# A change to a kernel

A Trainium2 kernel in raw Bass. Each change is traced through the code before it is run; then its result is given, and at the end why.

## The inputs

From the reference program:

~~~python
D_MODEL = 2048
BATCH = 1
SEQ = 256
DEPTH = 1
DEC_BATCH = 1
DEC_SEQ = 32
PAST_LEN = 256
CHUNK = 64
Q_BLOCK = 128
ROPE_THETA = 500000.0
EPS = 1e-6
A_HEADS = 8
A_KV_HEADS = 2
A_HEAD_DIM = 128
A_ROT = A_HEAD_DIM // 4
A_WIDTH = A_HEADS * A_HEAD_DIM
IDX_HEADS = 16
IDX_DIM = 64
IDX_ROT = IDX_DIM // 4
TOPK_MAX = 256
B_HEADS = 8
Q_LORA = 512
KV_LORA = 512
NOPE_DIM = 128
ROPE_DIM = 64
V_DIM = 128
B_WIDTH = B_HEADS * V_DIM
SPLIT_SIZES = (A_WIDTH, A_KV_HEADS * A_HEAD_DIM, A_KV_HEADS * A_HEAD_DIM, A_WIDTH,
               IDX_HEADS * IDX_DIM, IDX_DIM, IDX_HEADS,
               Q_LORA, KV_LORA, ROPE_DIM, B_WIDTH, 2 * D_MODEL)
PROJ_WIDTH = sum(SPLIT_SIZES)
kernel_name = 'dsa_mla_gated_hybrid_stream_step'
_drawn_inputs = setup_inputs
def setup_inputs(seed: int = 0) -> dict:
    key = jax.random.key(seed)
    ks = jax.random.split(key, 20)
    f32 = jnp.float32
    nrm = lambda k, shape, s: jax.random.normal(k, shape, f32) * s
    return {
        'x_prompt': nrm(ks[0], (BATCH, SEQ, D_MODEL), 1.0),
        'x_sample': nrm(ks[1], (DEC_BATCH, DEC_SEQ, D_MODEL), 1.0),
        'cache_a_k': nrm(ks[2], (DEPTH, DEC_BATCH, PAST_LEN, A_KV_HEADS, A_HEAD_DIM), 1.0),
        'cache_a_v': nrm(ks[3], (DEPTH, DEC_BATCH, PAST_LEN, A_KV_HEADS, A_HEAD_DIM), 1.0),
        'cache_idx_k': nrm(ks[4], (DEPTH, DEC_BATCH, PAST_LEN, IDX_DIM), 1.0),
        'cache_mla_ckv': nrm(ks[5], (DEPTH, DEC_BATCH, PAST_LEN, KV_LORA), 1.0),
        'cache_mla_krope': nrm(ks[6], (DEPTH, DEC_BATCH, PAST_LEN, ROPE_DIM), 1.0),
        'norm_g': 1.0 + nrm(ks[7], (DEPTH, D_MODEL), 0.01),
        'w_in': nrm(ks[8], (DEPTH, D_MODEL, PROJ_WIDTH), D_MODEL ** -0.5),
        'w_uq': nrm(ks[9], (DEPTH, Q_LORA, B_HEADS, NOPE_DIM + ROPE_DIM), Q_LORA ** -0.5),
        'q_norm_g': 1.0 + nrm(ks[10], (DEPTH, Q_LORA), 0.01),
        'kv_norm_g': 1.0 + nrm(ks[11], (DEPTH, KV_LORA), 0.01),
        'w_uk': nrm(ks[12], (DEPTH, KV_LORA, B_HEADS, NOPE_DIM), KV_LORA ** -0.5),
        'w_uv': nrm(ks[13], (DEPTH, KV_LORA, B_HEADS, V_DIM), KV_LORA ** -0.5),
        'w_o_a': nrm(ks[14], (DEPTH, A_WIDTH, D_MODEL), A_WIDTH ** -0.5),
        'w_o_b': nrm(ks[15], (DEPTH, B_WIDTH, D_MODEL), B_WIDTH ** -0.5),
        'w_out': nrm(ks[16], (DEPTH, D_MODEL, D_MODEL), D_MODEL ** -0.5),
        'final_g': 1.0 + nrm(ks[17], (D_MODEL,), 0.01),
    }
def setup_inputs(seed=0):
    import zlib
    import numpy as np
    out = dict(_drawn_inputs(seed))
    spreads = {}
    factors = {'cache_mla_krope': 3.687,
     'norm_g': 5.558,
     'q_norm_g': 8.0,
     'kv_norm_g': 5.511,
     'final_g': 5.651}
    for name, (base, spread) in spreads.items():
        noise = np.random.default_rng([zlib.crc32(name.encode()), seed]).standard_normal(out[name].shape)
        drawn = base * np.exp(spread * noise) if base else spread * noise
        out[name] = __import__('jax').numpy.asarray(drawn.astype(out[name].dtype))
    for name, factor in factors.items():
        out[name] = (out[name] * factor).astype(out[name].dtype)
    return out
~~~

## The kernel

This version passes the check below. Parts that the changes do not touch are left out, as marked.

~~~python
from contextlib import ExitStack
import numpy as np
import concourse.bass as bass
from concourse import mybir
F32 = mybir.dt.float32
F32R = mybir.dt.float32r
ALU = mybir.AluOpType
ACT = mybir.ActivationFunctionType
AX_X = mybir.AxisListType.X
P = 128
D_MODEL = 2048
SEQ, DEC, PAST = 256, 32, 256
NTOK = DEC + SEQ
NKEY = PAST + NTOK
# ... lines 15 to 17 left out
A_HEADS, A_KV, A_DIM = 8, 2, 128
GRP = A_HEADS // A_KV
IDX_HEADS, IDX_DIM = 16, 64
B_HEADS, NOPE, ROPE = 8, 128, 64
LORA = 512
KD = D_MODEL // P
KL = LORA // P
KH = KD // 2
# ... lines 26 to 28 left out
TAKEN = -3e38
A_SCALE = A_DIM ** -0.5
B_SCALE = (NOPE + ROPE) ** -0.5
COL_AQ, COL_AK, COL_AV, COL_AGATE, COL_IQ, COL_IK, COL_IW, COL_CQ, COL_CKV, COL_KR, COL_BGATE, COL_MG, PROJ = (
    0, 1024, 1280, 1536, 2560, 3584, 3648, 3664, 4176, 4688, 4752, 5776, 9872)
# ... lines 34 to 53 stand in the diff
    def add(self, ins):
        ins.then_inc(self.sem, 1)
# ... lines 56 to 60 left out
        self.it, self.per, self.start = it, per, self.n
    def leave(self, turns):
        assert self.n - self.start == self.per, (self.n - self.start, self.per)
        self.n, self.it = self.start + self.per * turns, None
def attention_units():
# ... lines 66 to 68 left out
        units += [("A", kind, h) for h in range(GRP * g, GRP * g + GRP) for kind in (1, 2)]
    for g in range(2):
# ... lines 71 to 76 stand in the diff
KEY_TILES = [[(0, P, 0), (P, P, 1), (2 * P, DEC, 2)], [(0, P, 3)], [(0, P, 3), (P, P, 4)]]
V_TILES = [0, P, NEW, PROMPT, PROMPT + P]
# ... lines 79 to 83 left out
def hybrid_layer(nc, d):
# ... lines 85 to 94 left out
    with ctx:
        def sem(name):
            return ctx.enter_context(nc.semaphore(name))
        def at(name, shape, offset, dtype=F32):
            t = nc.alloc_sbuf_tensor_at(name, shape, dtype, offset=offset)
            end = offset + 4 * int(np.prod(shape[1:]))
            assert end <= nc.sbuf_usable_end, (name, end)
            return t, end
        def row(start, *parts):
            made = []
            for name, shape, *dtype in parts:
                t, start = at(name, shape, start, *dtype)
# ... lines 107 to 160 stand in the diff
        raw_landed = [sem(f"raw_landed{i}") for i in range(RAW)]
        hi_done, lo_done, step_done = sem("hi_done"), sem("lo_done"), sem("step_done")
        pair_read, stage_used = sem("pair_read"), sem("stage_used")
        x_landed = [sem(f"x_landed{i}") for i in range(3)]
        consts_landed, past_landed, va_landed = sem("consts_landed"), sem("past_landed"), sem("va_landed")
        ckv_past_landed, res_landed, fg_landed = sem("ckv_past_landed"), sem("res_landed"), sem("fg_landed")
# ... lines 167 to 170 left out
        idx_ready, relu_done, idx_added = sem("idx_ready"), sem("relu_done"), sem("idx_added")
        lora_copied, sq_done, sumsq_ready, lat_var_done, lat_root_done, lat_normed = (
            sem(n) for n in ("lora_copied", "sq_done", "sumsq_ready", "lat_var_done", "lat_root_done", "lat_normed"))
# ... lines 174 to 179 stand in the diff
        pt_ready, pt_copied, o_ready, o_copied = (sem(n) for n in ("pt_ready", "pt_copied", "o_ready", "o_copied"))
        bias_done = sem("bias_done")
        uq_ready, uq_copied, q_roped = sem("uq_ready"), sem("uq_copied"), sem("q_roped")
        uk_ready, uk_copied, uv_ready, uv_copied = (sem(n) for n in ("uk_ready", "uk_copied", "uv_ready", "uv_copied"))
        gate_copied, gate_used, mg_exp, mg_done = (sem(n) for n in ("gate_copied", "gate_used", "mg_exp", "mg_done"))
        y_ready, y_read, m_done = sem("y_ready"), sem("y_read"), sem("m_done")
        hT_copied, ht_ready, h_added, h_squared, h_ready = (
# ... lines 187 to 189 left out
        kv_out, ckv_out, y_out = sem("kv_out"), sem("ckv_out"), sem("y_out")
        block = ctx.enter_context(nc.Block())
        def landed(step, it=0):
            return 16 * (step // RAW + 1) + (16 if step % RAW < 2 else 0) + 16 * it
        @block.sync
        def _(sp):
# ... lines 196 to 203 left out
            def load_w_in(group, turns, col):
                with sp.Fori(0, turns) as it:
                    for j in range(4):
                        load(steps_of(group) + j, w_in[:, KH * (j % 2):KH * (j % 2) + KH,
                                                       bass.ds(it * 512 + (col + 256 * (j // 2)), 256)], it)
            for half in range(2):
                dst = raw[:, half, :].rearrange("p (k n) -> p k n", k=KH)
                for m, col in enumerate((COL_IK, COL_KR)):
                    sp.dma_start(dst[:, :, m * P:(m + 1) * P],
                                 w_in[:, KH * half:KH * half + KH, col:col + P]).then_inc(raw_landed[half], 16)
            for j in range(8):
                col = COL_IQ + 256 * (j // 2)
# ... lines 216 to 228 stand in the diff
                for j in range(4):
                    w = (w_oa, w_ob)[j % 2]
                    load(STEP_Y + j, w[:, :, bass.ds(it * 512 + 256 * (j // 2), 256)], it)
            with sp.Fori(0, 4) as it:
# ... lines 233 to 240 stand in the diff
        @block.gpsimd
        def _(pool):
            pool.memset(ones[:], 1.0).then_inc(ones_set, 1)
# ... lines 244 to 278 left out
        def _(pe):
            def three(out, hi, lo, x_h, x_l, first, last):
                nc.tensor.matmul(out, hi, x_h, start=first, stop=False)
                nc.tensor.matmul(out, hi, x_l, start=False, stop=False)
                return nc.tensor.matmul(out, lo, x_h, start=False, stop=last)
# ... lines 284 to 298 stand in the diff
                for half in range(2):
                    half_group(steps_of(group) + half, group, half, x_hi, x_lo, it)
            def w_in_groups(group, turns):
                with pe.Fori(0, turns) as it:
                    for j in range(2):
                        w_in_group(group + j, it)
# ... lines 305 to 344 left out
            for u, (tt, heads) in enumerate(IDX_UNITS):
# ... lines 346 to 348 left out
                for i, h in enumerate(heads):
                    last = nc.tensor.matmul(ps[0:n, 4 + u % 4, i * nk:(i + 1) * nk], iq_t[:, h // 2, t0:t0 + n],
                                            ik_t[:, h % 2, k0:k0 + nk], start=True, stop=True)
                last.then_inc(idx_ready, 1)
# ... lines 353 to 358 stand in the diff
                    last = nc.tensor.matmul(ps[:, 4 + b, 0:NTOK], ones[:], sq_z[:, b, k, :],
                                            start=k == 0, stop=k == KL - 1)
                last.then_inc(sumsq_ready, 1)
            pe.wait_ge(ckv_past_landed, 16)
            for b in range(2):
                for k in range(2):
                    for t in range(2):
# ... lines 366 to 373 stand in the diff
                last.then_inc(tok_ready, 1)
# ... lines 375 to 389 left out
            def turn_probs(u):
# ... lines 391 to 396 stand in the diff
            def values(u):
# ... lines 398 to 400 left out
                    pe.wait_ge(o_copied, u)
# ... lines 402 to 407 stand in the diff
                            v = vb[0:nk, t, hh * P:(hh + 1) * P]
# ... lines 409 to 412 left out
                        last = nc.tensor.matmul(ps[:, 7, width * i:width * (i + 1)], v,
# ... lines 414 to 422 stand in the diff
                    if u > first:
# ... lines 424 to 433 stand in the diff
                hi, lo = weights(step, KL)
                for i in range(3):
# ... lines 436 to 438 left out
                    for k in range(KL):
                        cols = slice(i * P, (i + 1) * P)
# ... lines 441 to 463 left out
            for n in range(10):
# ... lines 465 to 479 left out
                if w == 4:
                    pe.wait_ge(uv_ready, n + 1)
                    pe.sem_inc(step_done, 1)
# ... lines 483 to 490 stand in the diff
                if isinstance(it, int) and group == 0:
                    pe.wait_ge(pair_read, G_END)
                else:
                    pe.wait_ge(y_read, 2 * group + b - 1 + 4 * it)
                hi, lo = weights(step, KH)
                for m in range(2):
                    for k in range(KH):
                        cols = slice(m * P, (m + 1) * P)
# ... lines 499 to 506 stand in the diff
                    branch_out(STEP_Y + j, j // 2, j % 2, it)
            def out_group(j, it=0):
                for half in range(2):
                    step = STEP_OUT + 2 * j + half
# ... lines 511 to 534 left out
        def _(act):
            def split_hi(step, it=0):
                act.wait_ge(raw_landed[step % RAW], landed(step, it))
                if step >= 2:
                    act.wait_ge(step_done, step - 1 + RAW * it)
                n = 1536 if STEP_UQ <= step < STEP_UK else 2048
                nc.scalar.copy(w_hi[:, step % 2, 0:n], raw[:, step % RAW, 0:n]).then_inc(hi_done, 1)
            def group_ready(group, it=0):
                act.wait_ge(step_done, steps_of(group) + 2 + RAW * it)
# ... lines 544 to 599 left out
            for u, (tt, heads) in enumerate(IDX_UNITS):
# ... lines 601 to 603 left out
                n, width = TOK[tt][1], KEYS[tt][1] * len(heads)
# ... lines 605 to 611 stand in the diff
                nc.scalar.copy(lat_tiles[:, 2 * (g - G_CQ):2 * (g - G_CQ) + 2, :], pair(g)).then_inc(pair_read, 1)
# ... lines 613 to 616 left out
            for b in range(2):
# ... lines 618 to 620 left out
                nc.scalar.copy(ckv_hi[:, 2 * b:2 * b + 2, 0:PAST],
# ... lines 622 to 631 stand in the diff
            def exponentials(u):
                branch, kind, _ = UNITS[u]
                nk = KEYS[kind][1]
# ... lines 635 to 640 stand in the diff
                                     accum_out=sum_p[:, u % 2:u % 2 + 1]).then_inc(p_ready, 1)
            def copy_turned(u):
                act.wait_ge(pt_ready, u + 1)
# ... lines 644 to 649 stand in the diff
                if full < len(tiles):
# ... lines 651 to 663 stand in the diff
                split_hi(STEP_UQ + 2 + j)
                for i in range(3):
# ... lines 666 to 674 left out
            for h in range(B_HEADS):
                act.wait_ge(uk_ready, h + 1)
                nc.scalar.copy(kb_t[:, h, :].rearrange("p (a t) -> p a t", a=2),
                               ps[:, 2 * (h % 2):2 * (h % 2) + 2, 0:NKEY // 2]).then_inc(uk_copied, 1)
# ... lines 679 to 686 stand in the diff
            def merge_exp(group, it=0):
                group_ready(group, it)
                gate_stage_free(group, it)
                nc.scalar.activation(gate_e[:, group % 2, :, :], pair(group), ACT.Exp,
                                     scale=-1.0).then_inc(pair_read, 1)
            for half in range(2):
# ... lines 693 to 699 stand in the diff
                    merge_exp(G_MG + j - 1, it)
# ... lines 701 to 725 left out
            def to_h_stage(j):
# ... lines 727 to 729 left out
                nc.scalar.copy(h_stage[:, j % 2, :, :], pair(j)).then_inc(hT_copied, 1)
            def squares(j):
                act.wait_ge(h_added, j + 1)
# ... lines 733 to 739 stand in the diff
            act.wait_ge(m_done, 8)
# ... lines 741 to 748 left out
            squares(6)
# ... lines 750 to 755 stand in the diff
            def settled(ins):
                dve.wait_ge(dve_self, own.add(ins))
            def split_lo(step, it=0):
                dve.wait_ge(hi_done, step + 1 + RAW * it)
                n = 1536 if STEP_UQ <= step < STEP_UK else 2048
                nc.vector.tensor_tensor(w_lo[:, step % 2, 0:n], raw[:, step % RAW, 0:n],
                                        w_hi[:, step % 2, 0:n].bitcast(F32), ALU.subtract).then_inc(lo_done, 1)
            def refine(r, v, t):
                settled(nc.vector.tensor_tensor(t, r, r, ALU.mult))
                settled(nc.vector.tensor_tensor(t, t, v, ALU.mult))
                settled(nc.vector.tensor_scalar(t, t, -0.5, 1.5, ALU.mult, ALU.add))
                settled(nc.vector.tensor_tensor(r, r, t, ALU.mult))
            nc.vector.memset(ss[:], 1.0).then_inc(ss_cleared, 1)
            dve.wait_ge(ss_done, 3)
# ... lines 770 to 776 stand in the diff
            split_lo(0)
# ... lines 778 to 836 left out
            for u, (tt, heads) in enumerate(IDX_UNITS):
                dve.wait_ge(relu_done, u + 1)
                n, nk = TOK[tt][1], KEYS[tt][1]
                for i, h in enumerate(heads):
# ... lines 841 to 845 left out
                    else:
                        ins = nc.vector.scalar_tensor_tensor(out=s, in0=r, scalar=w, in1=s, op0=ALU.mult, op1=ALU.add)
# ... lines 848 to 858 left out
            def selection(tt):
                n, nk = TOK[tt][1], KEYS[tt][1]
                w = work[0:n, tt, 0:nk]
                settled(nc.vector.tensor_tensor(w, w, score[0:n, tt, 0:nk], ALU.not_equal))
# ... lines 863 to 869 stand in the diff
                    take_eight(tt, r)
# ... lines 871 to 878 left out
            for b in range(2):
                dve.wait_ge(past_lat_hi, b + 1)
                cols = slice(2 * b, 2 * b + 2)
                nc.vector.tensor_tensor(ckv_lo[:, cols, 0:PAST], ps[:, 6 + b, :].rearrange("p (k t) -> p k t", k=2),
                                        ckv_hi[:, cols, 0:PAST].bitcast(F32), ALU.subtract).then_inc(past_lat_lo, 1)
# ... lines 884 to 889 stand in the diff
                                                   scalar=lora_g[:, b, k:k + 1], in1=lat_r[:, b, :], op0=ALU.mult,
                                                   op1=ALU.mult).then_inc(lat_normed, 1)
            dve.wait_ge(lat_normed, 2 * KL)
            dve.wait_ge(lat_hi, 1)
            nc.vector.tensor_tensor(cq_lo[:], lora_z[:, 0, :, :], cq_hi[:].bitcast(F32), ALU.subtract).then_inc(lat_lo, 1)
# ... lines 895 to 900 stand in the diff
                dve.wait_ge(scores_ready, u + 1)
                if branch == "A":
                    nc.vector.tensor_tensor_reduce(out=masked[:, i, 0:nk], in0=ps[:, bank, 0:nk], in1=work[:, kind, 0:nk],
                                                   scale=1.0, scalar=TAKEN, op0=ALU.add, op1=ALU.max,
# ... lines 905 to 910 left out
                nc.vector.tensor_scalar(neg_mx[:, i:i + 1], mx[:, i:i + 1], -(A_SCALE if branch == "A" else B_SCALE),
# ... lines 912 to 917 stand in the diff
                                        ALU.mult).then_inc(pn_ready, 1)
            def copy_out(u):
                branch, kind, h = UNITS[u]
                t0, n = TOK[kind]
# ... lines 922 to 925 left out
                                                ps[:, 7, 0:P].rearrange("p (h t) -> p h t", h=4))
# ... lines 927 to 942 stand in the diff
            shape = [P, 4, NTOK]
# ... lines 944 to 949 left out
            dve.wait_ge(ckv_out, 48)
            for n in range(10):
                dve.wait_ge(uv_ready, n + 1)
# ... lines 953 to 977 stand in the diff
            def gated(group, it=0):
                dve.wait_ge(pair_read, group + 1 + 2 * it)
# ... lines 980 to 1030 left out
            split_lo(STEP_OUT)
            merge_b(7)
# ... lines 1033 to 1063 stand in the diff
    for kind, (width, rot) in enumerate(((A_DIM, A_DIM // 4), (IDX_DIM, IDX_DIM // 4), (ROPE, ROPE))):
        half = rot // 2
# ... lines 1066 to 1105 left out
~~~

## The check

Each version is built for the chip and then run in the instruction-level simulator with its race detector on. The run must end, and the outputs must be finite and agree with the reference within bounds. A version can fail by a data race, a semaphore race, a deadlock, NaN or inf, wrong values, a read of memory that it has not written, or a refusal by the build. The simulator fills memory that was never written with NaN and refuses most reads of bytes that still belong to an earlier tile. The race detector takes semaphore waits and drains, with what follows from them, as order. Queue order serves between TensorE's matmuls and transposes, except in the row-tile case below; on another engine it does not order a compute instruction's write after an earlier compute instruction's read, whatever the distance. It also counts as data races, when nothing orders them, two engines on one PSUM bank and 32-partition quadrant, reads included; two matmuls from different row tiles of one tiling mode into one bank and quadrant; and two Pool instructions in which different Q7 cores both read or both write the same 16 partitions, the cores being counted from each operand's start partition. A wait on an engine's compute instruction covers its earlier compute instructions. Most reads of SBUF or PSUM bytes last written under another tensor's name are refused, padding included.

## Change 1, to the kernel above

~~~diff
--- before.py
+++ after.py
@@ -34,20 +34,25 @@
 TOK = [(0, DEC), (DEC, P), (DEC + P, P)]
 NEW = PAST
 PROMPT = PAST + DEC
+DVE_LAST, ACT_LAST = (1, 0), 2
 RAW = 4
-G_SMALL, G_IQ, G_AQ, G_AK, G_AV, G_CQ, G_MG, G_GATE, G_END = 0, 1, 5, 9, 10, 11, 15, 31, 39
+G_SMALL, G_IQ, G_AQ, G_AK, G_AV, G_CQ, G_FILL_A, G_FILL_B, G_MG, G_GATE, G_END = 0, 1, 5, 9, 10, 11, 15, 19, 23, 31, 39
 STEP_CQ = 2 * G_CQ
-STEP_UQ = 2 * G_MG
+STEP_FILL_A = 2 * G_FILL_A
+STEP_UQ = 2 * G_FILL_B
 STEP_UK = STEP_UQ + 4
 STEP_UV = STEP_UK + 2
-STEP_MG = STEP_UV + 2
-STEP_GATE = STEP_MG + 32
+STEP_FILL_B = STEP_UV + 2
+LATE = STEP_FILL_B - STEP_UQ
+STEP_MG = STEP_FILL_B + 8
+STEP_GATE = STEP_MG + 16
 STEP_Y = STEP_GATE + 16
 STEP_OUT = STEP_Y + 16
-STEP_END = STEP_OUT + 16
-LATE = STEP_MG - STEP_UQ
 def steps_of(group):
-    return 2 * group + (LATE if group >= G_MG else 0)
+    return 2 * group + (LATE if group >= G_FILL_B else 0)
+def merge_tile(group):
+    return {G_FILL_A: 8, G_FILL_B: 0, G_MG: 16}[max(g for g in (G_FILL_A, G_FILL_B, G_MG) if g <= group)] \
+        + 2 * (group - max(g for g in (G_FILL_A, G_FILL_B, G_MG) if g <= group))
 class Tally:
     def __init__(self, sem):
         self.sem, self.n, self.it, self.per = sem, 0, None, 0
@@ -71,6 +76,10 @@
         units.append(("B", 0, g))
         units += [("B", kind, h) for h in range(4 * g, 4 * g + 4) for kind in (1, 2)]
     return units
+PIECES = 16
+def pieces(turn, turns, filled):
+    left = PIECES - filled
+    return range(filled + turn * left // turns, filled + (turn + 1) * left // turns) if turn >= 0 else ()
 UNITS = attention_units()
 N_A = sum(u[0] == "A" for u in UNITS)
 KEYS = [(0, PAST + DEC), (PROMPT, P), (PROMPT, 2 * P)]
@@ -107,54 +116,60 @@
                 start = -(-start // 32) * 32
                 made.append(t)
             return (*made, start)
-        (x_hi, x_lo, raw, w_hi, w_lo, ident, ones, rope_tab, norm_g, lora_g, ss, var, root, rstd, newton,
+        (x_hi, x_lo, raw, w_hi, w_lo, ident, ones, rope_tab, norm_g, lora_g, ss, var, root, rstd,
          mx, neg_mx, sum_p, inv_p, o_base) = row(
             -(-nc.sbuf_base // 64) * 64,
             ("x_hi", [P, KD, NTOK], F32R), ("x_lo", [P, KD, NTOK], F32R), ("raw", [P, RAW, 2048]),
             ("w_hi", [P, 2, 2048], F32R), ("w_lo", [P, 2, 2048], F32R), ("ident_sb", [P, P]), ("ones", [P, P]),
             ("rope_sb", [P, 6, NTOK]), ("norm_g_sb", [P, KD]), ("lora_g", [P, 2, KL]), ("ss", [P, 4]),
-            ("var", [P, 4]), ("root", [P, 4]), ("rstd", [P, 4]), ("newton", [P, 4]), ("mx", [P, 2]),
+            ("var", [P, 4]), ("root", [P, 4]), ("rstd", [P, 4]), ("mx", [P, 2]),
             ("neg_mx", [P, 2]), ("sum_p", [P, 2]), ("inv_p", [P, 2]))
         o_t, arena = at("o_t", [P, 16, NTOK], o_base)
         sq_z, lat_var, lat_r, lat_t, _ = row(
             o_base, ("sq_z", [P, 2, KL, NTOK]), ("lat_var", [P, 2, NTOK]), ("lat_r", [P, 2, NTOK]),
             ("lat_t", [P, 2, NTOK]))
-        final_g, h_stage, h_sq, h_ss, _ = row(
-            o_base, ("final_g_sb", [P, D_MODEL]), ("h_stage", [P, 2, 2, NTOK]), ("h_sq", [P, 256]),
-            ("h_ss", [P, 3, 8]))
-        kr_t, probs, masked, probs_t, r1 = row(
-            arena, ("kr_t", [P, 2, NKEY]), ("probs", [P, 2, PAST + DEC]), ("masked", [P, 2, PAST + DEC]),
-            ("probs_t", [P, 2, 3, P]))
-        ckv_past, score, s_end = row(arena + 8 * NKEY, ("ckv_past", [P, 2, LORA]), ("score", [P, 3, PAST + DEC]))
-        assert s_end <= r1
-        (aq_t, ka_t, va_past, kv_tok, work, iw_tok, top8, ik_tok, kr_tok, r4) = row(
-            r1, ("aq_t", [P, 8, NTOK]), ("ka_t", [P, A_KV, NKEY]), ("va_past", [P, 2, 256]),
-            ("kv_tok", [P, 3, 512]), ("work", [P, 3, PAST + DEC]),
+        og_lo, _ = at("og_lo", [P, 16, NTOK], o_base, F32R)
+        at_x = arena + 8 * NKEY
+        at_f = at_x + 18432
+        at_y = at_f + 32 * NTOK
+        at_v = at_y + 32 * NTOK + 32 * NKEY + 16 * NTOK
+        kr_t, _ = at("kr_t", [P, 2, NKEY], arena)
+        x_tok, _ = at("x_tok", [P, 3, D_MODEL], at_y)
+        x_sq, _ = at("x_sq", [P, 2, D_MODEL], at_x)
+        probs_a, masked, probs_ta, aq_t, ka_t, va_past, kv_tok, work, at_l = row(
+            at_y, ("probs_a", [P, 2, PAST + DEC]), ("masked", [P, 2, PAST + DEC]), ("probs_ta", [P, 2, 3, P]),
+            ("aq_t", [P, 8, NTOK]), ("ka_t", [P, A_KV, NKEY]), ("va_past", [P, 2, 256]), ("kv_tok", [P, 3, 512]),
+            ("work", [P, 3, PAST + DEC]))
+        cq_hi, cq_lo, ckv_tok, iw_tok, top8, ik_tok, kr_tok, _ = row(
+            at_l, ("cq_hi", [P, KL, NTOK], F32R), ("cq_lo", [P, KL, NTOK], F32R), ("ckv_tok", [P, 3, LORA]),
             ("iw_tok", [P, 3, IDX_HEADS]), ("top8", [P, 2, 8]), ("ik_tok", [P, 3, P]), ("kr_tok", [P, 3, ROPE]))
-        iq_t, r5 = at("iq_t", [P, 8, NTOK], r4)
-        lora_z, _ = at("lora_z", [P, 2, KL, NTOK], r4)
-        (z_stage, z_shuf, z_cos, ik_t, ik_z, kr_swap, relu_ring, k_past, idx_past, kr_past, _) = row(
-            r5, ("z_stage", [P, 2, 2, NTOK]), ("z_shuf", [P, 2, NTOK]), ("z_cos", [P, 2, NTOK]),
-            ("ik_t", [P, 2, NKEY]), ("ik_z", [P, NTOK]), ("kr_swap", [P, NTOK]), ("relu_ring", [P, 4, 512]),
-            ("k_past", [P, 2, 256]), ("idx_past", [P, 2, 2 * IDX_DIM]), ("kr_past", [P, 2, 2 * ROPE]))
-        cq_hi, cq_lo, ckv_tok, r6 = row(
-            r5, ("cq_hi", [P, KL, NTOK], F32R), ("cq_lo", [P, KL, NTOK], F32R), ("ckv_tok", [P, 3, LORA]))
-        qr_z, vb, v_end = row(r4, ("qr_z", [P, 4, NTOK]), ("vb", [P, 5, 1024]))
+        ckv_past, score, s_end = row(at_y, ("ckv_past", [P, 2, LORA]), ("score", [P, 3, PAST + DEC]))
+        relu_ring, _ = at("relu_ring", [P, 4, 512], at_l)
+        k_past, idx_past, kr_past, _ = row(
+            at_l + 32 * NTOK, ("k_past", [P, 2, 256]), ("idx_past", [P, 2, 2 * IDX_DIM]), ("kr_past", [P, 2, 2 * ROPE]))
+        iq_t, _ = at("iq_t", [P, 8, NTOK], at_f)
+        lora_z, _ = at("lora_z", [P, 2, KL, NTOK], at_f)
+        z_stage, z_shuf, z_cos, ik_t, ik_z, kr_swap, _ = row(
+            at_x, ("z_stage", [P, 2, 2, NTOK]), ("z_shuf", [P, 2, NTOK]), ("z_cos", [P, 2, NTOK]),
+            ("ik_t", [P, 2, NKEY]), ("ik_z", [P, NTOK]), ("kr_swap", [P, NTOK]))
+        ckv_hi, ckv_lo, _ = row(at_x, ("ckv_hi", [P, KL, NKEY], F32R), ("ckv_lo", [P, KL, NKEY], F32R))
+        probs_b, probs_tb, p_end = row(at_x, ("probs_b", [P, 2, PAST + DEC]), ("probs_tb", [P, 2, 3, P]))
+        assert p_end <= at_f - 32 * NTOK
+        qn_t, kb_t, qr_z, v_start = row(
+            at_y, ("qn_t", [P, 8, NTOK]), ("kb_t", [P, B_HEADS, NKEY]), ("qr_z", [P, 4, NTOK]))
+        assert v_start == at_v
         qr_t = qr_z
-        qr_swap, _ = at("qr_swap", [P, 4, NTOK], r4 + 16 * NTOK)
-        ckv_hi, ckv_lo, _ = row(
-            max(r6, v_end), ("ckv_hi", [P, KL, NKEY], F32R), ("ckv_lo", [P, KL, NKEY], F32R))
-        qn_t, kb_t, b1 = row(r1, ("qn_t", [P, 8, NTOK]), ("kb_t", [P, B_HEADS, NKEY]))
-        assert b1 <= r4
-        merge_g, og_hi, og_lo, gate_e, gate_x, _ = row(
-            arena, ("merge_g", [P, 32, NTOK]), ("og_hi", [P, 16, NTOK], F32R), ("og_lo", [P, 16, NTOK], F32R),
-            ("gate_e", [P, 2, 2, NTOK]), ("gate_x", [P, 2, 2, NTOK]))
-        y_a, _ = at("y_a", [P, 2, NTOK], o_base)
-        y_b, _ = at("y_b", [P, 2, NTOK], o_base + 8 * NTOK)
+        vb, _ = at("vb", [P, 5, 1024], at_v)
+        qr_swap, _ = at("qr_swap", [P, 4, NTOK], at_l + 32 * NTOK)
+        merge_g, _ = at("merge_g", [P, 32, NTOK], at_f - 32 * NTOK)
+        og_hi, gate_e, gate_x, y_a, y_b, _ = row(
+            at_y + 64 * NTOK, ("og_hi", [P, 16, NTOK], F32R), ("gate_e", [P, 2, 2, NTOK]),
+            ("gate_x", [P, 2, 2, NTOK]), ("y_a", [P, 2, NTOK]), ("y_b", [P, 2, NTOK]))
         m_hi, m_lo = x_hi, x_lo
-        x_tok, _ = at("x_tok", [P, 3, D_MODEL], r1)
-        x_sq, _ = at("x_sq", [P, 2, D_MODEL], r4)
-        h_tok, _ = at("h_tok", [P, 3, D_MODEL], arena)
+        h_tok, _ = at("h_tok", [P, 3, D_MODEL], at_f - 32 * NTOK)
+        final_g, h_stage, h_sum, h_sq, h_ss, _ = row(
+            at_y + 64 * NTOK, ("final_g_sb", [P, D_MODEL]), ("h_stage", [P, 2, 2, NTOK]),
+            ("h_sum", [P, 2, 3, 256]), ("h_sq", [P, 256]), ("h_ss", [P, 3, 8]))
         ps = ctx.enter_context(nc.psum_tensor("ps", [P, 8, 512], F32))
         def pair(n):
             return ps[:, 2 * (n % 2):2 * (n % 2) + 2, 0:NTOK]
@@ -174,6 +189,7 @@
         lat_hi, lat_lo, past_lat_ready, past_lat_hi, past_lat_lo, tok_ready, tok_copied = (
             sem(n) for n in ("lat_hi", "lat_lo", "past_lat_ready", "past_lat_hi", "past_lat_lo", "tok_ready",
                              "tok_copied"))
+        h_weighted, h_rstd, h_ready_act = sem("h_weighted"), sem("h_rstd"), sem("h_ready_act")
         ones_set, ss_cleared, h_cleared = sem("ones_set"), sem("ss_cleared"), sem("h_cleared")
         scores_ready, scores_read, neg_ready, p_ready, pn_ready = (
             sem(n) for n in ("scores_ready", "scores_read", "neg_ready", "p_ready", "pn_ready"))
@@ -216,13 +232,15 @@
                 load(steps_of(G_IQ) + j, w_in[:, KH * (j % 2):KH * (j % 2) + KH, col:col + 256])
             load_w_in(G_AQ, 3, COL_AQ)
             load_w_in(G_CQ, 2, COL_CQ)
+            load_w_in(G_FILL_A, 2, COL_MG + P * merge_tile(G_FILL_A))
             for j in range(4):
                 load(STEP_UQ + j, w_uq[:, :, 384 * j:384 * j + 384], part=slice(0, 4 * 384))
             for j in range(2):
                 load(STEP_UK + j, w_uk[:, :, 512 * j:512 * j + 512])
             for j in range(2):
                 load(STEP_UV + j, w_uv[:, :, 512 * j:512 * j + 512])
-            load_w_in(G_MG, 8, COL_MG)
+            load_w_in(G_FILL_B, 2, COL_MG + P * merge_tile(G_FILL_B))
+            load_w_in(G_MG, 4, COL_MG + P * merge_tile(G_MG))
             load_w_in(G_GATE, 2, COL_AGATE)
             load_w_in(G_GATE + 4, 2, COL_BGATE)
             with sp.Fori(0, 4) as it:
@@ -233,8 +251,12 @@
                 for j in range(4):
                     load(STEP_OUT + j, w_out[:, KH * (j % 2):KH * (j % 2) + KH,
                                              bass.ds(it * 512 + 256 * (j // 2), 256)], it)
-            for tt, (t0, n) in enumerate(TOK):
-                sp.wait_ge(h_ready, tt + 1)
+            for i, tt in enumerate((*DVE_LAST, ACT_LAST)):
+                (t0, n) = TOK[tt]
+                if tt == ACT_LAST:
+                    sp.wait_ge(h_ready_act, 1)
+                else:
+                    sp.wait_ge(h_ready, i + 1)
                 dst = d["y_sample"] if tt == 0 else d["y_prompt"][t0 - DEC:t0 - DEC + n, :]
                 sp.dma_start(dst, h_tok[0:n, tt, :]).then_inc(y_out, 16)
             sp.wait_ge(y_out, 48)
@@ -284,15 +306,26 @@
             def weights(step, k):
                 cols = 1536 if STEP_UQ <= step < STEP_UK else 2048
                 return [w[:, step % 2, 0:cols].rearrange("p (k n) -> p k n", k=k) for w in (w_hi, w_lo)]
+            def half_tile(step, group, half, m, x_h, x_l):
+                hi, lo = weights(step, KH)
+                cols = slice(m * P, (m + 1) * P)
+                for k in range(KH):
+                    last = three(pair(group)[:, m, :], hi[:, k, cols], lo[:, k, cols], x_h[:, KH * half + k, :],
+                                 x_l[:, KH * half + k, :], half == 0 and k == 0, half == 1 and k == KH - 1)
+                return last
             def half_group(step, group, half, x_h, x_l, it=0):
                 pe.wait_ge(lo_done, step + 1 + RAW * it)
-                hi, lo = weights(step, KH)
-                for m in range(2):
-                    for k in range(KH):
-                        cols = slice(m * P, (m + 1) * P)
-                        last = three(pair(group)[:, m, :], hi[:, k, cols], lo[:, k, cols], x_h[:, KH * half + k, :],
-                                     x_l[:, KH * half + k, :], half == 0 and k == 0, half == 1 and k == KH - 1)
-                last.then_inc(step_done, 1)
+                half_tile(step, group, half, 0, x_h, x_l)
+                half_tile(step, group, half, 1, x_h, x_l).then_inc(step_done, 1)
+            def fill(first_group, i):
+                group, half, m = first_group + i // 4, i // 2 % 2, i % 2
+                if i % 4 == 0:
+                    pe.wait_ge(pair_read, group - 1)
+                if m == 0:
+                    pe.wait_ge(lo_done, steps_of(group) + half + 1)
+                last = half_tile(steps_of(group) + half, group, half, m, x_hi, x_lo)
+                if m == 1:
+                    last.then_inc(step_done, 1)
             def w_in_group(group, it=0):
                 if group >= 2:
                     pe.wait_ge(pair_read, group - 1 + 2 * it)
@@ -353,6 +386,7 @@
             w_in_groups(G_CQ, 2)
             pe.wait_ge(ones_set, 1)
             pe.wait_ge(relu_done, len(IDX_UNITS))
+            fill(G_FILL_A, 0)
             for b in range(2):
                 pe.wait_ge(sq_done, b + 1)
                 for k in range(KL):
@@ -366,8 +400,10 @@
                         last = nc.tensor.transpose(ps[:, 6 + b, (2 * k + t) * P:(2 * k + t + 1) * P],
                                                    ckv_past[:, t, (2 * b + k) * P:(2 * b + k + 1) * P], ident[:])
                 last.then_inc(past_lat_ready, 1)
+            for i in range(1, 4):
+                fill(G_FILL_A, i)
             pe.wait_ge(lat_normed, 2 * KL)
-            pe.wait_ge(past_lat_lo, 1)
+            pe.wait_ge(past_lat_lo, 2)
             for tt, (t0, n) in enumerate(TOK):
                 for k in range(KL):
                     last = nc.tensor.transpose(ps[0:n, 4 + tt, k * P:(k + 1) * P], lora_z[:, 1, k, t0:t0 + n], ident[:])
@@ -391,6 +427,7 @@
                 pe.wait_ge(pn_ready, u + 1)
                 if u >= 1:
                     pe.wait_ge(pt_copied, u)
+                probs = (probs_a, probs_b)[u >= N_A]
                 for j, (off, nk, _) in enumerate(KEY_TILES[UNITS[u][1]]):
                     last = nc.tensor.transpose(ps[0:nk, 6, j * P:(j + 1) * P], probs[:, u % 2, off:off + nk], ident[:])
                 last.then_inc(pt_ready, 1)
@@ -402,6 +439,7 @@
                 tiles = KEY_TILES[kind]
                 heads = range(4 * h, 4 * h + 4) if branch == "B" and kind == 0 else [h]
                 width = P // len(heads)
+                probs_t = (probs_ta, probs_tb)[u >= N_A]
                 for i, hh in enumerate(heads):
                     for j, (_, nk, t) in enumerate(tiles):
                         if branch == "B":
@@ -414,9 +452,11 @@
                                                 probs_t[0:nk, u % 2, j, width * i:width * (i + 1)],
                                                 start=j == 0, stop=j == len(tiles) - 1)
                 last.then_inc(o_ready, 1)
-            def attention(first, end):
+            def attention(first, end, group, filled):
                 scores(first)
                 for u in range(first, end):
+                    for i in pieces(u - first, end - first, filled):
+                        fill(group, i)
                     if u + 1 < end:
                         scores(u + 1)
                     turn_probs(u)
@@ -424,10 +464,10 @@
                         values(u - 1)
                 values(end - 1)
             pe.wait_ge(tok_copied, 3)
-            pe.wait_ge(past_lat_lo, 2)
             pe.wait_ge(va_landed, 16)
-            attention(0, N_A)
-            pe.wait_ge(pair_read, G_MG)
+            attention(0, N_A, G_FILL_A, 4)
+            pe.wait_ge(lat_lo, 2)
+            pe.wait_ge(pair_read, G_FILL_B)
             for j in range(4):
                 step = STEP_UQ + j
                 pe.wait_ge(lo_done, step + 1)
@@ -483,8 +523,8 @@
             pe.wait_ge(q_roped, 1)
             pe.wait_ge(uk_copied, B_HEADS)
             pe.wait_ge(uv_copied, 10)
-            attention(N_A, len(UNITS))
-            w_in_groups(G_MG, 8)
+            attention(N_A, len(UNITS), G_FILL_B, 0)
+            w_in_groups(G_MG, 4)
             w_in_groups(G_GATE, 4)
             def branch_out(step, group, b, it=0):
                 pe.wait_ge(lo_done, step + 1 + RAW * it)
@@ -499,8 +539,9 @@
                         last = three(ps[:, 2 * b + m, 0:NTOK], hi[:, k, cols], lo[:, k, cols], og_hi[:, 8 * b + k, :],
                                      og_lo[:, 8 * b + k, :], k == 0, k == KH - 1)
                 last.then_inc(step_done, 1)
-            pe.wait_ge(gate_used, G_END - G_MG)
             for j in range(4):
+                if j < 2:
+                    pe.wait_ge(gate_used, G_END - G_MG - 4 * (1 - j))
                 branch_out(STEP_Y + j, j // 2, j % 2)
             with pe.Fori(0, 3) as it:
                 for j in range(4, 8):
@@ -605,7 +646,7 @@
                 nc.scalar.activation(relu_ring[0:n, u % 4, 0:width], ps[0:n, 4 + u % 4, 0:width], ACT.Relu,
                                      scale=IDX_DIM ** -0.5).then_inc(relu_done, 1)
             lat_tiles = lora_z[:].rearrange("p b k t -> p (b k) t")
-            for g in range(G_CQ, G_MG):
+            for g in range(G_CQ, G_FILL_A):
                 for half in range(2):
                     split_hi(2 * g + 2 + half)
                 group_ready(g)
@@ -622,10 +663,12 @@
                                ps[:, 6 + b, :].rearrange("p (k t) -> p k t", k=2)).then_inc(past_lat_hi, 1)
             act.wait_ge(lat_var_done, 1)
             nc.scalar.activation(lat_t[:], lat_var[:], ACT.Sqrt).then_inc(lat_root_done, 1)
+            split_hi(STEP_FILL_A + 2)
             act.wait_ge(lat_normed, KL)
             nc.scalar.copy(cq_hi[:], lora_z[:, 0, :, :]).then_inc(lat_hi, 1)
             act.wait_ge(lat_normed, 2 * KL)
             nc.scalar.copy(ckv_hi[:, :, NEW:NKEY], lora_z[:, 1, :, :]).then_inc(lat_hi, 1)
+            split_hi(STEP_FILL_A + 3)
             for tt, (_, n) in enumerate(TOK):
                 act.wait_ge(tok_ready, tt + 1)
                 nc.scalar.copy(ckv_tok[0:n, tt, :], ps[0:n, 4 + tt, :]).then_inc(tok_copied, 1)
@@ -635,6 +678,7 @@
                 act.wait_ge(neg_ready, u + 1)
                 if u >= 2:
                     act.wait_ge(pt_ready, u - 1)
+                probs = (probs_a, probs_b)[u >= N_A]
                 src = masked[:, u % 2, 0:nk] if branch == "A" else ps[:, 4 + u % 2, 0:nk]
                 nc.scalar.activation(probs[:, u % 2, 0:nk], src, ACT.Exp, bias=neg_mx[:, u % 2:u % 2 + 1],
                                      scale=A_SCALE if branch == "A" else B_SCALE,
@@ -644,6 +688,7 @@
                 if u >= 2:
                     act.wait_ge(o_ready, u - 1)
                 tiles = KEY_TILES[UNITS[u][1]]
+                probs_t = (probs_ta, probs_tb)[u >= N_A]
                 full = sum(nk == P for _, nk, _ in tiles)
                 last = nc.scalar.copy(probs_t[:, u % 2, 0:full, :],
                                       ps[:, 6, 0:full * P].rearrange("p (j q) -> p j q", j=full))
@@ -651,13 +696,28 @@
                     nk = tiles[full][1]
                     last = nc.scalar.copy(probs_t[0:nk, u % 2, full, :], ps[0:nk, 6, full * P:(full + 1) * P])
                 last.then_inc(pt_copied, 1)
-            def attention(first, end):
+            def fill_exp(group):
+                group_ready(group)
+                t = merge_tile(group)
+                nc.scalar.activation(merge_g[:, t:t + 2, :], pair(group), ACT.Exp, scale=-1.0).then_inc(pair_read, 1)
+            def after(group, i):
+                if i % 2 == 1:
+                    split_hi(steps_of(group) + i // 2 + 2)
+                if i % 4 == 3:
+                    fill_exp(group + i // 4)
+            def attention(first, end, group, filled):
                 exponentials(first)
                 for u in range(first, end):
+                    for i in pieces(u - first - 1, end - first, filled):
+                        after(group, i)
+                    copy_turned(u)
                     if u + 1 < end:
                         exponentials(u + 1)
-                    copy_turned(u)
-            attention(0, N_A)
+                for i in pieces(end - first - 1, end - first, filled):
+                    after(group, i)
+            act.wait_ge(lat_lo, 2)
+            fill_exp(G_FILL_A)
+            attention(0, N_A, G_FILL_A, 4)
             act.wait_ge(kv_out, 12 * 16)
             act.wait_ge(o_ready, N_A)
             for j in range(4):
@@ -679,8 +739,9 @@
                 if h % 4 == 3:
                     split_hi(STEP_UV + h // 4)
             for half in range(2):
-                split_hi(STEP_MG + half)
-            attention(N_A, len(UNITS))
+                split_hi(STEP_FILL_B + half)
+            act.wait_ge(uv_ready, 10)
+            attention(N_A, len(UNITS), G_FILL_B, 0)
             def gate_stage_free(group, it):
                 if not (isinstance(it, int) and group < G_MG + 2):
                     act.wait_ge(gate_used, group - G_MG - 1 + 2 * it)
@@ -693,7 +754,7 @@
                 split_hi(STEP_MG + 2 + half)
             act.wait_ge(o_copied, len(UNITS))
             merge_exp(G_MG)
-            with act.Fori(0, 7) as it:
+            with act.Fori(0, 3) as it:
                 for j in range(2, 4):
                     for half in range(2):
                         split_hi(STEP_MG + 2 * j + half, it)
@@ -733,7 +794,7 @@
                 for tt, (_, n) in enumerate(TOK):
                     if j + tt:
                         act.wait_ge(h_squared, 3 * j + tt)
-                    nc.scalar.activation(h_sq[0:n, :], h_tok[0:n, tt, 256 * j:256 * j + 256], ACT.Square,
+                    nc.scalar.activation(h_sq[0:n, :], h_sum[0:n, j % 2, tt, :], ACT.Square,
                                          accum_out=h_ss[0:n, tt, j:j + 1]).then_inc(h_squared, 1)
             for half in range(2):
                 split_hi(STEP_OUT + half)
@@ -750,6 +811,11 @@
             squares(7)
             act.wait_ge(h_var_done, 1)
             nc.scalar.activation(root[:, 0:3], var[:, 0:3], ACT.Sqrt).then_inc(h_root_done, 1)
+            act.wait_ge(h_rstd, 1)
+            act.wait_ge(h_weighted, 1)
+            n = TOK[ACT_LAST][1]
+            nc.scalar.activation(h_tok[0:n, ACT_LAST, :], h_tok[0:n, ACT_LAST, :], ACT.Copy,
+                                 scale=rstd[0:n, ACT_LAST:ACT_LAST + 1]).then_inc(h_ready_act, 1)
         @block.vector
         def _(dve):
             own = Tally(dve_self)
@@ -770,7 +836,7 @@
             nc.vector.tensor_scalar(var[:, 0:3], ss[:, 0:3], 1.0 / D_MODEL, EPS, ALU.mult, ALU.add).then_inc(var_done, 1)
             dve.wait_ge(root_done, 1)
             settled(nc.vector.reciprocal(rstd[:, 0:3], root[:, 0:3]))
-            refine(rstd[:, 0:3], var[:, 0:3], newton[:, 0:3])
+            refine(rstd[:, 0:3], var[:, 0:3], root[:, 0:3])
             for tt, (_, n) in enumerate(TOK):
                 nc.vector.tensor_scalar(x_tok[0:n, tt, :], x_tok[0:n, tt, :], rstd[0:n, tt:tt + 1], None,
                                         ALU.mult).then_inc(xn_done, 1)
@@ -863,7 +929,7 @@
                 settled(nc.vector.tensor_scalar(w, w, -1.0, -NEG, ALU.add, ALU.mult))
             rounds = [(1, r) for r in range(TOPK_PROMPT // 8)] + [(2, r) for r in range(TOPK_PROMPT // 8)] \
                 + [(0, r) for r in range(TOPK_SAMPLE // 8)]
-            n_steps = STEP_UQ - STEP_CQ
+            n_steps = STEP_FILL_A - STEP_CQ
             for i in range(n_steps):
                 split_lo(STEP_CQ + 2 + i)
                 for tt, r in rounds[i * len(rounds) // n_steps:(i + 1) * len(rounds) // n_steps]:
@@ -884,6 +950,7 @@
             dve.wait_ge(lat_root_done, 1)
             settled(nc.vector.reciprocal(lat_r[:], lat_t[:]))
             refine(lat_r[:], lat_var[:], lat_t[:])
+            split_lo(STEP_FILL_A + 2)
             for b in range(2):
                 for k in range(KL):
                     nc.vector.scalar_tensor_tensor(out=lora_z[:, b, k, :], in0=lora_z[:, b, k, :],
@@ -895,6 +962,7 @@
             dve.wait_ge(lat_hi, 2)
             nc.vector.tensor_tensor(ckv_lo[:, :, NEW:NKEY], lora_z[:, 1, :, :], ckv_hi[:, :, NEW:NKEY].bitcast(F32),
                                     ALU.subtract).then_inc(lat_lo, 1)
+            split_lo(STEP_FILL_A + 3)
             def row_max(u):
                 branch, kind, _ = UNITS[u]
                 nk, bank, i = KEYS[kind][1], 4 + u % 2, u % 2
@@ -912,6 +980,7 @@
                                         None, ALU.mult).then_inc(neg_ready, 1)
             def normalise(u):
                 nk, i = KEYS[UNITS[u][1]][1], u % 2
+                probs = (probs_a, probs_b)[u >= N_A]
                 dve.wait_ge(p_ready, u + 1)
                 settled(nc.vector.reciprocal(inv_p[:, i:i + 1], sum_p[:, i:i + 1]))
                 nc.vector.tensor_scalar(probs[:, i, 0:nk], probs[:, i, 0:nk], inv_p[:, i:i + 1], None,
@@ -927,16 +996,35 @@
                 else:
                     ins = nc.vector.tensor_copy(o_t[:, base + h, t0:t0 + n], ps[:, 7, 0:P])
                 ins.then_inc(o_copied, 1)
-            def attention(first, end):
+            def fill_sigmoid(group):
+                dve.wait_ge(pair_read, group + 1)
+                t = merge_tile(group)
+                g = merge_g[:, t:t + 2, :]
+                settled(nc.vector.tensor_scalar(g, g, 1.0, None, ALU.add))
+                settled(nc.vector.reciprocal(g, g))
+            def attention(first, end, group, filled):
                 row_max(first)
                 for u in range(first, end):
+                    normalise(u)
+                    before = [i for i in pieces(u - first - 1, end - first, filled)]
+                    for i in before:
+                        if i % 2 == 1:
+                            split_lo(steps_of(group) + i // 2 + 2)
                     if u + 1 < end:
                         row_max(u + 1)
-                    normalise(u)
                     if u > first:
                         copy_out(u - 1)
+                    for i in before:
+                        if i % 4 == 3:
+                            fill_sigmoid(group + i // 4)
                 copy_out(end - 1)
-            attention(0, N_A)
+                for i in pieces(end - first - 1, end - first, filled):
+                    if i % 2 == 1:
+                        split_lo(steps_of(group) + i // 2 + 2)
+                    if i % 4 == 3:
+                        fill_sigmoid(group + i // 4)
+            fill_sigmoid(G_FILL_A)
+            attention(0, N_A, G_FILL_A, 4)
             for j in range(2, 5):
                 split_lo(STEP_UQ + j)
             dve.wait_ge(uq_copied, 12)
@@ -953,25 +1041,25 @@
                 nc.vector.tensor_copy(vb[:, n % 5, 512 * (n // 5):512 * (n // 5) + 512], ps[:, n % 4, :])\
                     .then_inc(uv_copied, 1)
             for half in range(2):
-                split_lo(STEP_MG + half)
-            attention(N_A, len(UNITS))
+                split_lo(STEP_FILL_B + half)
+            attention(N_A, len(UNITS), G_FILL_B, 0)
             def merge_sigmoid(group, it=0):
                 dve.wait_ge(pair_read, group + 1 + 2 * it)
                 e = gate_e[:, group % 2, :, :]
                 settled(nc.vector.tensor_scalar(e, e, 1.0, None, ALU.add))
                 settled(nc.vector.reciprocal(e, e))
-                nc.vector.tensor_copy(merge_g[:, bass.ds(it * 4 + 2 * (group - G_MG), 2), :], e)\
+                nc.vector.tensor_copy(merge_g[:, bass.ds(it * 4 + merge_tile(group), 2), :], e)\
                     .then_inc(gate_used, 1)
             for half in range(2):
                 split_lo(STEP_MG + 2 + half)
             merge_sigmoid(G_MG)
-            with dve.Fori(0, 7) as it:
+            with dve.Fori(0, 3) as it:
                 own.enter(it, 4)
                 for j in range(2, 4):
                     for half in range(2):
                         split_lo(STEP_MG + 2 * j + half, it)
                     merge_sigmoid(G_MG + j - 1, it)
-            own.leave(7)
+            own.leave(3)
             for half in range(2):
                 split_lo(STEP_GATE + half)
             merge_sigmoid(G_GATE - 1)
@@ -1033,31 +1121,42 @@
             split_lo(STEP_OUT + 1)
             def add_residual(j):
                 dve.wait_ge(ht_ready, j + 1)
+                if j >= 2:
+                    dve.wait_ge(h_squared, 3 * (j - 1))
+                cols = slice(256 * j, 256 * j + 256)
                 for tt, (_, n) in enumerate(TOK):
-                    h = h_tok[0:n, tt, 256 * j:256 * j + 256]
-                    last = nc.vector.tensor_tensor(h, h, ps[0:n, 4 + tt, 0:256], ALU.add)
+                    last = nc.vector.tensor_tensor(h_sum[0:n, j % 2, tt, :], h_tok[0:n, tt, cols],
+                                                   ps[0:n, 4 + tt, 0:256], ALU.add)
                 last.then_inc(h_added, 1)
+                dve.wait_ge(h_added, j + 1)
+                for tt, (_, n) in enumerate(TOK):
+                    last = nc.vector.tensor_tensor(h_tok[0:n, tt, cols], h_sum[0:n, j % 2, tt, :],
+                                                   final_g[0:n, cols], ALU.mult)
+                return last
             for half in range(2):
                 split_lo(STEP_OUT + 2 + half)
             nc.vector.memset(h_ss[:], 1.0).then_inc(h_cleared, 1)
             dve.wait_ge(res_landed, 48)
+            dve.wait_ge(fg_landed, 16)
             for j in range(2, 8):
                 for half in range(2):
                     split_lo(STEP_OUT + 2 * j + half)
                 add_residual(j - 2)
             add_residual(6)
-            add_residual(7)
+            add_residual(7).then_inc(h_weighted, 1)
             dve.wait_ge(h_squared, 24)
             settled(nc.vector.tensor_reduce(ss[:, 0:3], h_ss[:], AX_X, ALU.add))
             nc.vector.tensor_scalar(var[:, 0:3], ss[:, 0:3], 1.0 / D_MODEL, EPS, ALU.mult, ALU.add)\
                 .then_inc(h_var_done, 1)
             dve.wait_ge(h_root_done, 1)
             settled(nc.vector.reciprocal(rstd[:, 0:3], root[:, 0:3]))
-            refine(rstd[:, 0:3], var[:, 0:3], newton[:, 0:3])
-            dve.wait_ge(fg_landed, 16)
-            for tt, (_, n) in enumerate(TOK):
-                nc.vector.scalar_tensor_tensor(out=h_tok[0:n, tt, :], in0=h_tok[0:n, tt, :], scalar=rstd[0:n, tt:tt + 1],
-                                               in1=final_g[0:n, :], op0=ALU.mult, op1=ALU.mult).then_inc(h_ready, 1)
+            refine(rstd[:, 0:3], var[:, 0:3], root[:, 0:3])
+            nc.vector.sem_inc(h_rstd, 1)
+            dve.wait_ge(h_weighted, 1)
+            for i, tt in enumerate(DVE_LAST):
+                n = TOK[tt][1]
+                nc.vector.tensor_scalar(h_tok[0:n, tt, :], h_tok[0:n, tt, :], rstd[0:n, tt:tt + 1], None, ALU.mult)\
+                    .then_inc(h_ready, 1)
 def rope_tables():
     pos = np.concatenate([PAST + np.arange(DEC), np.arange(SEQ)]).astype(np.float32)
     tables = np.zeros((6, P, NTOK), np.float32)
~~~

### Trace

**1. Hunks in order.**
- Constants: G_FILL_A=15, G_FILL_B=19, G_MG=23. Steps now: FILL_A 30, UQ 38, UK 42, UV 44, FILL_B 46, MG 54, GATE 70, Y 86, OUT 102. `merge_tile` and `pieces` are new.
- Layout: almost every SBUF address; `newton` dropped, `h_sum` added, `probs` split into `_a` and `_b`.
- Semaphores `h_weighted`, `h_rstd`, `h_ready_act`.
- SP: two fill loads, shorter MG load, new output order.
- PE: `half_tile`, `fill` (banks 0-3), `past_lat_lo` 2, `attention` with fills, split `gate_used` wait.
- ACT: fill splits, `fill_exp`, reordered attention, `uv_ready` 10, final scaling of tile 2.
- DVE: matching `split_lo`s, `fill_sigmoid`, reordered attention, weighted residual through `h_sum`.

**2. Step numbering.** `steps_of(19)`=38+8=46, `steps_of(23)`=54, `steps_of(31)`=70; each agrees with its constant. Before A attention, ACT's loop over groups 11..14 splits up to step 31, and DVE's 8 steps from 24 also end at 31. Steps 32 and 33 are the explicit ones. Odd i=5..15 give 30+i//2+2 = 34..39, ending at UQ+1; ACT goes on with `STEP_UQ + 2 + j`. In B, 46 and 47 are explicit and odd i=1..15 give 48..55, then `STEP_MG + 2 + half` = 56. No step is missed or doubled.

**3. Can the fills deadlock?** Piece 0 waits `pair_read` 14 and `lo_done` 31. Piece 1 raises `step_done` to 31, which `split_hi(32)` needs; piece 2 needs `lo_done` 32, already there. Piece 3 raises `step_done` to 32, which `split_hi(33)` needs. Piece 4 (group 16) waits `pair_read` 15 and lo_done 33, and DVE's `split_lo(32)` comes before `lat_normed`. In the loop, PE at u runs pieces(u); ACT and DVE handle pieces(u) at u+1, after copy_turned's predecessor and normalise. `copy_turned(u)` needs `turn_probs(u)`, which needs `normalise(u)`, which needs exp(u), issued in ACT's trip u-1. No cycle appears.

**4. PSUM.** Fills use banks 0-3; scores 4,5; turns 6; values 7. Group g waits `pair_read` ≥ g-1, so group g-2 is read. UQ waits `pair_read` 19 = G_FILL_B. Token transposes reach bank 6 after `past_lat_lo` 2 and banks 4,5 after `lat_normed`. Banks are ordered.

**5. merge_g.** One tile is 1152 bytes; base at_x+9216. Tiles 8..15 lie on at_f..at_y, which is `lora_z`. `fill_exp(G_FILL_A)` follows `act.wait_ge(lat_lo, 2)` and the `tok_ready` waits, so DVE, PE and ACT's own earlier reads (through `lat_hi`) are over. Tiles 0..7 lie over `ckv_lo`; `act.wait_ge(uv_ready, 10)` closes that, and closes `probs_b` over `ckv_hi` too. Tiles 16..31 lie over `qn_t` and `kb_t`, and MG starts after `o_copied` of all units. Loop tiles: 18+4·it and 20+4·it for it=0..2, then 30; correct.

**6. Tail.** `add_residual(j)` waits `h_squared` 3(j-1), which is squares(j-2), before reusing `h_sum[j%2]`. Its own `h_added` wait orders the add before the multiply, and at j-1 covers the multiply of j-2. The ACT lines between are left out. `h_rstd` comes after a settled refine. `h_weighted` is on DVE's last multiply. ACT takes tile 2, DVE tiles 1 and 0; SP's counts 1 and 2 match. `root` as scratch is written after the settled reciprocal. `gate_used` 12 covers 8 merge plus 4 A-gate groups.

**7. Layout offsets from at_y.** probs_a 0, masked 2304, probs_ta 4608, aq_t 7680, ka_t 16896, va_past 21248, kv_tok 23296, work 29440, at_l 32896. From at_l: cq_hi 0, cq_lo 4608, ckv_tok 9216..15360, iw_tok, top8, ik_tok, kr_tok after. `relu_ring` covers at_l..+8192, over cq_hi/cq_lo: DVE finishes reading it before `lat_normed`, which ACT waits for. `k_past` and its row start at at_l+9216, read before ckv_tok is written.

**8. Is `qr_z` safe?** It covers at_y+26624..31232, on `kv_tok` and `work`. `act.wait_ge(kv_out, 12 * 16)` and `act.wait_ge(o_ready, N_A)` stand before the UQ work, covering the outgoing DMAs of kv_tok and the mask reads.

**9. Is `qr_swap` safe?** `at("qr_swap", [P, 4, NTOK], at_l + 32 * NTOK)` starts at at_l+9216 and ends at at_l+13824. That is the first 4608 bytes of `ckv_tok`. In the old layout `qr_swap` was r4+4608..9216 and `ckv_tok` r4+18432..24576, so they were disjoint. `ckv_tok` is filled by ACT (`tok_copied`) and read by three outgoing DMAs counted in `ckv_out` (48).

The write of `qr_swap` belongs to the query rope, between `uq_ready` and `q_roped`; its exact line is left out, in the UQ copies or in DVE's block after `dve.wait_ge(uq_copied, 12)`. The printed wait `dve.wait_ge(ckv_out, 48)` comes after that block, guarding `vb` (which overlapped ckv_tok before as well).

**10. Does another wait cover it?** ACT's `kv_out` 12×16 is a different semaphore: twelve DMAs, matching k, v, ik and kr for three tiles, with ckv counted separately. The Trainium skill's DMA page states that DMAs through the same engine or queue are not ordered in completion and that only the completion semaphore tells. So `kv_out` says nothing about ckv_tok's DMAs. The diff adds no `ckv_out` wait before the rope. Elapsed time through A attention is no order for the detector. The DMA reads of ckv_tok and the write of qr_swap stay unordered.

**11. Another moved read-in.** `ckv_past` now lies at at_y, under `x_tok`; formerly it was clear of it. Its DMA's guard is left out. If it follows the `va_past` load, which had to wait for x_tok already, it is safe; this stays open. It would also be a race.

**12. Weighing.** Step numbering, banks and the tail hold. The printed lines leave `qr_swap` over `ckv_tok` with the only printed `ckv_out` wait coming too late, so the race detector should report a DMA read against an engine write on every schedule. The forecast is a data race; the remaining chance of a pass rests on an earlier `ckv_out` wait in the lines left out.

Verdict before the run: it fails with a data race (chance of passing: 12 in 100).

### Result

The version failed with a data race.

~~~text
RaceCondition: Single-core race (core 0)
WRITE(qr_swap_113) without proper synchronization with prior op READ(ckv_tok_86) that updates ckv_out to 16, but this WRITE only waited on ckv_out >= 0. The prior op is SDMA packets on SWDGE queue 0 (qPoolDynamic) engines 0,1,2,3,4,5,6,7,8,9,10,11,12,13,14,15 (#24 on engine 0).
Prior Instruction I-576 :  PL DMACopy wait:S[tok_copied]>=3 out=[dt.float32@out_new_ckv_sample_set:[[512, 32], [1, 512]]] in=[dt.float32@ckv_tok_86_set:[[1536, 32], [1, 512]]] queue=qPoolDynamic mode=Copy oob_is_err=True cce_op=AluOpType.bypass single_packet=False ant_dge_precooked=False  update:S[ckv_out]+=16
Current Instruction I-4765 : ACT TensorCopy out=[dt.float32@qr_swap_113_set:[[1152, 32], [1, 288]]] in=[dt.float32@ps_set+132096:[[4096, 32], [1, 288]]] 
~~~

## Trying a fix

Steps 9 and 10 found this. I-4765, ACT's copy into `qr_swap_113`, waited on `ckv_out` >= 0, while I-576 reads `ckv_tok_86` and raises it to 16. ACT needs all three DMAs' 48 before the query copies, beside its `kv_out` wait; DVE's wait comes too late.

~~~diff
--- before.py
+++ after.py
@@ -720,4 +720,5 @@
             attention(0, N_A, G_FILL_A, 4)
             act.wait_ge(kv_out, 12 * 16)
+            act.wait_ge(ckv_out, 48)
             act.wait_ge(o_ready, N_A)
             for j in range(4):
~~~

Three DMAs of 16 make 48, the count that DVE already waits for. They need only `tok_copied` 3, which ACT raises before A attention, so the added wait should close no cycle. Every later write by ACT into `qr_swap` follows it in ACT's order. The risk is a second fault that the first hid, in the B fills, `og_lo` over `o_t` or the loads of `final_g` and `h_tok`, whose guards are left out; the printed orders there hold. Chance of passing: 80 in 100.

The patched version passed the check.

The run confirms that 48 on `ckv_out` orders all three reads of `ckv_tok` before the `qr_swap` copies, with no deadlock; the patched version was not run on a chip. The patch cures the fault. It gives up any overlap of those DMAs with ACT's UQ work from the added line on. A wait just before the first `qr_swap` copy would do as well, but that line is left out.

## Why change 1 failed

The deciding rule is from the Trainium skill's DMA page: a DMA is finished once its full completion increment has arrived, and here nothing that ACT had waited for showed that. Before the change `qr_swap` ended at `r4` + 9216 and `ckv_tok` began at `r4` + 18432, so nothing had to be ordered between these two.

A chip could thus send query values out in `out_new_ckv_sample`. A whole attention phase lies between, so corruption there may be rare (not run).

The trace in hindsight. The forecast was right. Steps 9 and 10 decided it and hold: the first by the offsets of the two buffers, the second by keeping `kv_out` apart from `ckv_out`. The recounted step constants and offsets agree with the code.

Step 9 left the writer open because its line is left out; the message names an ACT copy from PSUM. Step 10's reading of the twelve copies as "k, v, ik and kr for three tiles" rests on lines left out. Step 11's doubt about `ckv_past` under `x_tok` is settled for the simulator: the patched version keeps that layout and passes. The same pass supports the deadlock, bank and tail checks.

To carry over. When a change moves buffers in a shared arena, list for each moved buffer the old users of its new bytes, outgoing DMAs included, and look for what orders them ahead of the first write, such as a wait on that DMA's own semaphore or on an instruction that is itself ordered after such a wait; a wait that guards a later buffer on the same bytes may come too late.
